# A change to a kernel

A Trainium2 kernel in Tile. Each change is traced through the code before it is run; then its result is given, and at the end why.

## The inputs

From the reference program:

~~~python
D_MODEL = 1024
BATCH = 1
SEQ = 256
DEPTH = 2
N_MIXERS = 4
HEADS_PER_GROUP = 4
GROUP_WIDTH = D_MODEL // N_MIXERS
HD = GROUP_WIDTH // HEADS_PER_GROUP
MIX_WIDTH = N_MIXERS * GROUP_WIDTH
NSA_HEADS = HEADS_PER_GROUP
NSA_CMP_LEN = 32
NSA_CMP_STRIDE = 16
NSA_CMP_HIDDEN = 4 * HD
NSA_SEL_LEN = 64
NSA_TOPK = 16
NSA_WINDOW = 512
DIFF_HEADS = HEADS_PER_GROUP
DIFF_QK_DIM = HD // 2
DIFF_V_DIM = HD
GLA_HEADS = HEADS_PER_GROUP
GLA_DK = HD // 2
GLA_DV = HD
GLA_GATE_RANK = 16
GLA_TAU = 16.0
HG_HEADS = HEADS_PER_GROUP
HG_DK = HD
HG_DV = HD
CHUNK = 64
Q_BLOCK = 128
D_FF = 7 * D_MODEL // 2
N_EXPERTS = 8
TOP_K = 2
D_FF_EXPERT = 7 * D_MODEL // 2
PLE_DIM = 256
EPS = 1e-6
NEG = -1e30
BIG = 1e30
IN_COLS = sum(IN_SPLITS)
kernel_name = 'hybrid_nsa_diff_gla_hgrn2_moe_block'
~~~

The reference program's inputs, by name, type and shape:

~~~text
x: float32 [1, 256, 1024]
p: float32 [2, 1, 256, 256]
norm_attn: float32 [2, 1024]
w_in: float32 [2, 1024, 3228]
w_out: float32 [2, 1024, 1024]
nsa_cmp_pos: float32 [2, 2, 32, 64]
nsa_cmp_w1: float32 [2, 2, 2048, 256]
nsa_cmp_w2: float32 [2, 2, 256, 64]
nsa_qk_gain: float32 [2, 4, 64]
diff_qk_gain: float32 [2, 2, 32]
diff_lambda: float32 [2, 4, 32]
diff_norm: float32 [2, 64]
gla_w_gate2: float32 [2, 16, 128]
gla_b_gate: float32 [2, 128]
gla_norm: float32 [2, 64]
hgrn_lb_logits: float32 [2, 256]
hgrn_norm: float32 [2, 64]
norm_ffn: float32 [2, 1024]
ffn_w_gate: float32 [1, 1024, 3584]
ffn_w_up: float32 [1, 1024, 3584]
ffn_w_down: float32 [1, 3584, 1024]
moe_router: float32 [1, 1024, 8]
moe_w_gate: float32 [1, 8, 1024, 3584]
moe_w_up: float32 [1, 8, 1024, 3584]
moe_w_down: float32 [1, 8, 3584, 1024]
ple_norm: float32 [2, 1024]
ple_w_gate: float32 [2, 1024, 1024]
ple_w_proj: float32 [2, 256, 1024]
~~~

## The kernel

This version passes the check below. Parts that the changes do not touch are left out, as marked.

~~~python
import math
from bisect import bisect
from contextlib import ExitStack, contextmanager
import numpy as np
import concourse.bass as bass
import concourse.tile as tile
from concourse import mybir
from concourse._compat import with_exitstack
F32 = mybir.dt.float32
F32R = mybir.dt.float32r
BF16 = mybir.dt.bfloat16
U8 = mybir.dt.uint8
I32 = mybir.dt.int32
U32 = mybir.dt.uint32
AF = mybir.ActivationFunctionType
ALU = mybir.AluOpType
AX = mybir.AxisListType
P = 128
D = 1024
NK = D // P
DEPTH = 2
EPS = 1e-6
NEG = -1e30
N_EXP = 8
NB = 7
RAW = 2048
PAR = {}
_o = 0
for _n, _w in (("lam", 128), ("dn", 64), ("gn", 64), ("rn", 64), ("lb", 512), ("cg", 6), ("pos", 32),
               ("w2", 256), ("wg2", 128), ("esel", 3 * 10), ("rsel", 3 * 128), ("sel", 64), ("dup", 256), ("hm2", 2),
               ("hm4", 4), ("hm2m", 2), ("hm4m", 4), ("hm4s", 4), ("valid", 2)):
    PAR[_n] = slice(_o, _o + _w)
    _o += _w
NPAR = _o
CF = {}
_o = 0
for _n, _w in (("ident", 128), ("iota", 128), ("iota8", 8), ("fold", 8), ("halves", 64)):
    CF[_n] = slice(_o, _o + _w)
    _o += _w
NCF = _o
CB = {}
# ... lines 42 to 45 left out
NCB = _o
TURNS = ((0, 0), (0, 1), (0, 2), (0, 3), (1, 3), (1, 0), (1, 1), (1, 2))
W = (50.0, 34.0, 20.0, 28.0)
LEVELS = (256, 128, 64, 32, 16, 8, 4, 2)
_L = [("L", n, b) for n in range(4) for b in range(NB)]
_S = [("S", n, b) for n in range(4) for b in range(NB)]
UNITS = _L[:2]
for _n in range(len(_S)):
    UNITS += _S[_n:_n + 1] + _L[_n + 2:_n + 3]
def rank_of(kind, n):
    return n if kind == "S" else n + 3
@with_exitstack
def decoder_trunk(ctx: ExitStack, tc: tile.TileContext, A, out):
    nc = tc.nc
    sb = ctx.enter_context(tc.tile_pool(name="sb", bufs=1))
    ps = ctx.enter_context(tc.tile_pool(name="ps", bufs=1, space=bass.MemoryType.PSUM))
    dr = ctx.enter_context(tc.tile_pool(name="dr", bufs=1, space=bass.MemoryType.DRAM))
    BUFS = {"raw": 4, "hi": 2, "lo": 2, "x": 2, "C": 1, "M": 1, "S2": 6, "S1": 10, "g": 1, "sm": 20,
            "sm2": 4, "d": 2, "c": 4, "e": 2}
    MIXER = {"qn": (2, 4096), "qd": (2, 4096), "ll": (2, 3168), "k2": (3, 2048), "tc": (1, 4608), "A1": (2, 1024),
             "q": (1, 4096), "S8": (4, 8192), "k1": (3, 1024), "par": (1, 4 * NPAR)}
    FFN = ({"raw+": (2, 8192), "hi+": (2, 8192), "lo+": (2, 8192), "x": (2, 8192), "S1+": (4, 1024)},
# ... lines 68 to 72 left out
    def phase_pool(name, bufs):
        with tc.tile_pool(name=name, bufs=1, reuse_waits="tile") as pool:
            for tag, (n, size) in bufs.items():
                count[0] += 1
                pool.tile([P, size // 4], F32, name=f"{tag}_{count[0]}", tag=tag, bufs=n)
            phase.update(pool=pool, bufs={tag: n for tag, (n, _) in bufs.items()})
            turn.update(hi=0, lo=0)
            yield
            phase.clear()
    def T(tag, shape, dt=F32, keep=False):
        count[0] += 1
        name = f"{tag}_{count[0]}"
        if phase and tag + "+" in phase["bufs"] and not keep:
            n = BUFS[tag] + phase["bufs"][tag + "+"]
            turn[tag] = (turn.get(tag, -1) + 1) % n
            if turn[tag] >= BUFS[tag]:
                return phase["pool"].tile(shape, dt, name=name, tag=tag + "+", bufs=n - BUFS[tag])
        if tag in BUFS and (keep or not (phase and tag in phase["bufs"])):
            return sb.tile(shape, dt, name=name, tag=tag, bufs=BUFS[tag])
        return phase["pool"].tile(shape, dt, name=name, tag=tag, bufs=phase["bufs"][tag])
    def PS(tag, shape, dt=F32):
        count[0] += 1
        return ps.tile(shape, dt, name=f"p{tag}_{count[0]}", tag="p" + tag, bufs=BUFS[tag])
    V, S, G, PE = nc.vector, nc.scalar, nc.gpsimd, nc.tensor
    def f(ap):
        return ap.bitcast(F32)
    def act_copy(o, i, scale=1.0):
        return S.activation(o, i, AF.Copy, scale=scale)
    plan = []
    chosen = []
    def expert_tile(name, unit, t):
        kind, n, b = unit
        def at_(e):
            return A[name][e, b, t] if name == "moe_gu" else A[name][e, 2 * b + t]
        if (kind, n) == ("L", 0):
            return at_(0)
        return lambda: at_(bass.ds(chosen[rank_of(kind, n)], 1)).rearrange("e p n -> (e p) n")
    def plan_layer(i):
        c = A["win_c"][i]
# ... lines 112 to 136 left out
    at = [0, 0]
    def known():
        return at[0] < len(plan) and (chosen or not callable(plan[at[0]]))
    def load_next():
        if at[0] < len(plan):
            src = plan[at[0]]
            src = src() if callable(src) else src
            n = src.shape[1]
            t = T("raw", [P, RAW], keep=bisect(ends, at[0]) != bisect(ends, at[1]))
            nc.sync.dma_start(t[:, :n], src)
            ring.append(t[:, :n])
            at[0] += 1
    def pop():
        while known() and (at[0] < at[1] + BUFS["raw"] + phase["bufs"].get("raw+", 0) - 1 or at[0] <= at[1]):
            load_next()
        at[1] += 1
        return ring.pop(0)
    latest = {}
    def split(x, o_hi, o_lo, note=True):
        a = act_copy(o_hi, x)
        b = V.tensor_tensor(o_lo, x, f(o_hi), op=ALU.subtract)
        if note:
            latest.update(act=a, dve=b)
        return a, b
    ready = []
    fence = {}
    def ahead(n, parts=2, keep=False):
        ready.extend([pop_split(parts, keep) for _ in range(n)])
    def hold():
        fence.update(latest)
    def follow(ins, before):
        tc.add_manual_dep(ins.ins, before.ins.name,
                          mybir.DependencyInfo(mybir.DependencyClass.NoSync, mybir.DependencyReason.DATA),
                          reason="order")
    def after(ins, eng):
        if eng in fence:
            follow(ins, fence[eng])
    @contextmanager
    def in_order():
        line.append(None)
        yield
        line.clear()
    line = []
    def pe(ins):
        if line:
            if line[0]:
                follow(ins, line[0])
            line[0] = ins
    def pop_split(parts=2, keep=False):
        if ready:
            return ready.pop(0)
        r = pop()
        n = r.shape[1]
        hi, lo = T("hi", [P, RAW], F32R, keep)[:, :n], T("lo", [P, RAW], F32R, keep)[:, :n]
        for c in range(0, n, n // parts):
            cs = slice(c, c + n // parts)
            a, b = split(r[:, cs], hi[:, cs], lo[:, cs], False)
            after(a, "act")
            after(b, "dve")
        return hi, lo
    def mm3(o, lh, ll, rh, rl, start, stop):
        pe(PE.matmul(o, lh, rh, start=start, stop=False))
        pe(PE.matmul(o, lh, rl, start=False, stop=False))
        pe(PE.matmul(o, ll, rh, start=False, stop=stop))
    def mm(o, l, r, start=True, stop=True):
        pe(PE.matmul(o, l, r, start=start, stop=stop, skip_group_check=True))
    h = sb.tile([P, 2, D], F32, name="h")
    cf = sb.tile([P, NCF], F32, name="cf")
    nc.sync.dma_start(h[:, 0, :], A["x"][0])
    nc.sync.dma_start(cf[:, :P], A["const_f"][:, :P])
    one = sb.tile([P, 1], F32, name="one")
    V.memset(one, 1.0)
    ident = cf[:, CF["ident"]]
    def transpose(o, i):
        pe(PE.transpose(o, i, ident[:i.shape[0], :i.shape[0]]))
    mhalf = sb.tile([P, 8], F32, name="mhalf")
    V.memset(mhalf, -0.5)
    def root(r, x):
        S.activation(r, x, AF.Ln)
        S.activation(r, r, AF.Exp, scale=-0.5)
        V.tensor_tensor(x, x, r, op=ALU.mult)
        V.scalar_tensor_tensor(x, x, -0.5, r, op0=ALU.mult, op1=ALU.mult)
        V.scalar_tensor_tensor(r, x, 1.5, r, op0=ALU.add, op1=ALU.mult)
    def rstd(ss, n, w):
        r = T("sm", [P, w])
        V.tensor_scalar(r[:n], ss[:n], EPS, None, op0=ALU.add)
        G.tensor_tensor(r[:n], r[:n], mhalf[:n, :w], op=ALU.pow)
        return r
    def gain_row(name, i):
        g = T("g", [P, D])
        src = A[name]
        nc.scalar.dma_start(g, bass.AP(tensor=src.tensor, offset=src.offset + i * D, ap=[[0, P], [1, D]]))
        return g
    def norm(g, cn, x, t):
        ss = T("sm", [P, 2])
        for q in range(2):
            cols = slice(q * 512, (q + 1) * 512)
            S.activation(cn[:, t, cols], h[:, t, cols], AF.Square, scale=1.0 / 32.0, accum_out=ss[:, q:q + 1])
        rs = T("sm", [P, 1])
        V.scalar_tensor_tensor(rs, ss[:, 0:1], EPS, ss[:, 1:2], op0=ALU.add, op1=ALU.add)
        G.tensor_tensor(rs, rs, mhalf[:, :1], op=ALU.pow)
        for q in range(2):
            cols = slice(q * 512, (q + 1) * 512)
            V.scalar_tensor_tensor(cn[:, t, cols], h[:, t, cols], rs, g[:, cols], op0=ALU.mult, op1=ALU.mult)
            transposed(cn, t, q, *x)
    def two(keep=False):
        return T("x", [P, NK, 256], F32R, keep), T("x", [P, NK, 256], F32R, keep)
    def transposed(x, t, q, xh, xl):
        pt = PS("e", [P, 4, P])
        for c in range(4):
            transpose(pt[:, c, :], x[:, t, (4 * q + c) * P:(4 * q + c + 1) * P])
        split(pt, xh[:, 4 * q:4 * q + 4, t * P:(t + 1) * P], xl[:, 4 * q:4 * q + 4, t * P:(t + 1) * P])
    g_next = gain_row("norm_attn", 0)
    nc.sync.dma_start(h[:, 1, :], A["x"][1])
    cb = sb.tile([P, NCB], BF16, name="cb")
    msk = sb.tile([P, 7, 64], U8, name="msk")
    identb = cb[:, CB["ident"]]
    router = sb.tile([P, NK * 8], F32, name="router")
# ... lines 255 to 268 left out
    def product_part(acc, q, xh, xl, w=None, ts=(0, 1), k0=0):
        wh, wl = [v.rearrange("p (k n) -> p k n", k=2) for v in w or pop_split()]
        for t in ts:
            for n in range(2):
                for kk in range(2):
                    k = 2 * q + kk - k0
                    o = acc[t][n]
                    begun[id(o)] = (o, begun.get(id(o), (o, 0))[1] + 1)
                    mm3(o, xh[:, k, t * P:(t + 1) * P], xl[:, k, t * P:(t + 1) * P],
                        wh[:, kk, n * 512:(n + 1) * 512], wl[:, kk, n * 512:(n + 1) * 512],
                        begun[id(o)][1] == 1, begun[id(o)][1] == NK)
                yield 1.3
    def now(stream):
        while True:
            try:
                next(stream)
            except StopIteration as e:
                return e.value
# ... lines 287 to 303 left out
    def first_norm(g):
        cn = T("C", [P, 2, D])
        x = two(True)
        ahead(2, keep=True)
        for t in range(2):
            norm(g, cn, x, t)
        return x
    def mixers(i, g_attn, x):
# ... lines 312 to 327 left out
        def t_group():
            acc = [PS("d", [P, 424]) for _ in range(2)]
            for q in range(2):
                yield from t_part(acc, q, (0, 1))
            return acc
        def t_part(acc, q, ts, w=None):
            wh, wl = [v.rearrange("p (k n) -> p k n", k=4) for v in w or pop_split()]
            for kk in range(4):
                for t in ts:
                    k = 4 * q + kk
                    mm3(acc[t], xh[:, k, t * P:(t + 1) * P], xl[:, k, t * P:(t + 1) * P],
                        wh[:, kk, :], wl[:, kk, :], k == 0, k == NK - 1)
                yield 0.55 * len(ts)
        def c_pair():
            wh, wl = pop_split()
            wh = wh.rearrange("p (k n) -> p k n", k=NK)
            wl = wl.rearrange("p (k n) -> p k n", k=NK)
            o = PS("d", [P, 2, 256])
            for c in range(2):
                for k in range(NK):
                    mm3(o[:, c, :], wh[:, k, c * P:(c + 1) * P], wl[:, k, c * P:(c + 1) * P],
                        xh[:, k, :], xl[:, k, :], k == 0, k == NK - 1)
                    if k % 4 == 3:
                        yield 1.3
            return o
# ... lines 353 to 368 left out
        V.tensor_scalar(nsf, nsf, 1.0, None, op0=ALU.add)
# ... lines 370 to 381 left out
        S.activation(ls, ls, AF.Exp, scale=-1.0)
        S.activation(ls, ls, AF.Ln, bias=one)
        V.scalar_tensor_tensor(ls, z, 0.0, ls, op0=ALU.min, op1=ALU.subtract)
# ... lines 385 to 424 left out
        V.tensor_scalar(xk, pst, EPS, None, op0=ALU.add)
# ... lines 426 to 433 left out
        V.tensor_tensor(kn, kn, pr, op=ALU.mult)
# ... lines 435 to 442 left out
        V.tensor_tensor(dk, dk, pr, op=ALU.mult)
# ... lines 444 to 447 left out
        def spread(dst, src, m, n):
            for a in range(n):
                act_copy(dst[:, a, :], src, m[:, a:a + 1])
# ... lines 451 to 468 left out
        def finish(m, t, po):
            osl = mix[:, t, m * 256:(m + 1) * 256].rearrange("p (h d) -> p h d", d=64)
            s2 = T("S1", [P, 4, 64])
            S.activation(s2, po, AF.Square, scale=0.125)
            ss = T("sm", [P, 4])
            V.tensor_reduce(ss, s2, axis=AX.X, op=ALU.add)
            rs = rstd(ss, P, 4)
            if m == 1:
                V.tensor_tensor(osl, po, ngain.unsqueeze(1).to_broadcast([P, 4, 64]), op=ALU.mult)
            else:
                V.tensor_tensor(osl, po, osl, op=ALU.mult)
            V.tensor_tensor(osl, osl, rs.unsqueeze(2).to_broadcast([P, 4, 64]), op=ALU.mult)
        ngain = T("sm2", [P, 64])
        S.mul(ngain, par[:, PAR["dn"]], 1.0 - lam_init)
        def scores(qs, heads, t, ka):
            o = PS("c", [P, len(heads), (t + 1) * P])
            for a, hd in enumerate(heads):
                mm(o[:, a, :], qs[:, hd, t * P:(t + 1) * P], ka[:, :(t + 1) * P], True, False)
                mm(o[:, a, t * P:], identb, cb[:, CB["causal"]], False, True)
            return o
# ... lines 489 to 501 left out
        def turned(t, p, on_act):
            n = p.shape[1]
            pt = PS("c", [P, n, t + 1, P])
            for a in range(n):
                for kb in range(t + 1):
                    transpose(pt[:, a, kb, :], p[:, a, kb * P:(kb + 1) * P])
            s = T("S2", [P, n, t + 1, P])
            if on_act:
                act_copy(s, pt)
            else:
                V.tensor_copy(s, pt)
            return s
        def weighted(po, s, vof):
            for a in range(s.shape[1]):
                for kb in range(s.shape[2]):
                    mm(po[:, a, :], s[:, a, kb, :], vof(a, kb), kb == 0, kb == s.shape[2] - 1)
# ... lines 518 to 556 left out
        def differential(t, c, hs):
# ... lines 558 to 560 left out
            W = T("A1", [P, n, (t + 1) * P])
# ... lines 562 to 580 left out
        V.tensor_reduce(le, lt, axis=AX.X, op=ALU.add)
# ... lines 582 to 584 left out
        V.tensor_scalar(lc, lc, lam_init, None, op0=ALU.add)
        def halves(ap, B):
            return ap.rearrange("p (b s r) -> p b s r", s=2, r=B // 2)
        def decays(c):
            src = slice(268, 396) if c == 0 else slice((c - 1) * P, c * P)
            E = T("S8", [P, 8, 256])
# ... lines 591 to 610 left out
        def head_pair(E, q, d):
            Z = T("S8", [P, 2, 8, P])
# ... lines 613 to 619 left out
            for t in range(2):
                for a in range(2):
                    act_copy(at_[t][:, a, :], ident, d[:, t, a:a + 1])
                for ns in ((7, 6, 5, 4), (3, 2, 1)):
# ... lines 624 to 626 left out
                    for j, n in enumerate(ns):
                        B = LEVELS[n]
# ... lines 629 to 638 left out
        def linear_out(m, at4, vcol, ts=(0, 1)):
            for t in ts:
                po = PS("e", [P, 4, 64])
                for a in range(4):
                    at_ = at4[a // 2]
                    vs = slice(vcol + a * 64, vcol + a * 64 + 64)
                    if t:
                        mm(po[:, a, :], at_[2][:, a % 2, :], Vt[:, 0, vs], True, False)
                    mm(po[:, a, :], at_[t][:, a % 2, :], Vt[:, t, vs], t == 0, True)
                finish(m, t, po)
                yield 1.5
# ... lines 650 to 655 left out
        block = {}
        def compressed():
# ... lines 658 to 662 left out
            for j in range(2):
                for s in range(2):
                    rows = slice(64 * s, 64 * s + 64)
                    srcv = bass.AP(tensor=pd.tensor, offset=pd[rows, j, s:s + 1].offset,
                                   ap=[pd[rows].ap[0], (2, 16), (16, 15)])
                    pos = par[rows, PAR["pos"]][:, j * 16:(j + 1) * 16].unsqueeze(2).to_broadcast([64, 16, 15])
                    V.tensor_tensor(Xc[rows, j, :, :15], srcv, pos, op=ALU.add)
            ph = PS("e", [P, 256])
            for j in range(2):
# ... lines 672 to 754 left out
        def silu(o, x):
            S.activation(o, x, AF.Exp, scale=-1.0)
            G.tensor_scalar(o, o, 1e37, 1.0, op0=ALU.min, op1=ALU.add)
            r = T("S1", [P, 256])
            S.activation(r, o, AF.Ln)
            S.activation(r, r, AF.Exp, scale=-1.0)
            V.tensor_tensor(o, o, r, op=ALU.mult)
            V.scalar_tensor_tensor(o, o, -2.0, r, op0=ALU.add, op1=ALU.mult)
            V.scalar_tensor_tensor(o, o, -1.0, x, op0=ALU.mult, op1=ALU.mult)
        def gain(m, nm):
            sl = mix[:, :, m * 256:(m + 1) * 256].rearrange("p t (h d) -> p t h d", d=64)
            G.tensor_tensor(sl, sl, par[:, PAR[nm]].unsqueeze(1).unsqueeze(1).to_broadcast([P, 2, 4, 64]),
                            op=ALU.mult)
        def softmaxes():
# ... lines 769 to 774 left out
            for n in range(len(units) + 2):
                if n < len(units):
                    u = units[n]
                    if u[0] is nsa_cmp:
                        yield from need("cmp")
                    if u[0] is differential:
                        yield from need("dq")
                        yield from need("T1")
# ... lines 783 to 786 left out
        def linear():
            yield from need("g")
            E = yield from decays(0)
# ... lines 790 to 792 left out
            E = yield from decays(1)
# ... lines 794 to 797 left out
            E = yield from decays(2)
            a1 = yield from head_pair(E, qr[:, 2:4, :], d0[:, :, 6:8])
            return a0, a1
        def need(what):
            while what not in done:
                yield 0
        mx, oacc = {}, []
        def turned_group(q):
            mx[q] = T("S2", [P, 2, 256], F32R), T("S2", [P, 2, 256], F32R)
        def turn_part(q, t):
            pt = PS("d", [P, 2, P])
            for c in range(2):
                transpose(pt[:, c, :], mix[:, t, (2 * q + c) * P:(2 * q + c + 1) * P])
            tk = slice(t * P, (t + 1) * P)
            split(pt, mx[q][0][:, :, tk], mx[q][1][:, :, tk])
        def project(q):
            turned_group(q)
            for t in range(2):
                turn_part(q, t)
            return product_part(oacc, q, *mx[q], k0=2 * q)
        def outputs():
            yield from need("softmaxes")
            yield from need("dense")
            oacc.extend([PS("c", [P, 512]) for _ in range(2)] for _ in range(2))
            yield from project(0)
            yield from project(1)
            yield from need("gla")
            yield from project(2)
        g_ffn = gain_row("norm_ffn", i)
        _, _, at4, _ = weave((dense(), W[0]), (softmaxes(), W[1]), (linear(), W[2]), (outputs(), W[3]))
        w = pop_split()
        def rest(t):
            if 3 not in mx:
                turned_group(3)
            now(linear_out(3, at4, r_i, (t,)))
            turn_part(3, t)
            now(product_part(oacc, 3, *mx[3], w, (t,), k0=6))
        return g_ffn, oacc, rest
    def layer(i, g_attn, x):
        with phase_pool(f"mixers{i}", MIXER):
            given = mixers(i, g_attn, x)
        with phase_pool(f"ffn{i}", FFN[i]):
            return feed_forward(i, *given)
    def feed_forward(i, g_ffn, acc, rest):
        for t in range(2):
            rest(t)
        ahead((3, 2)[i], 4)
        pTh, pTl = [v.rearrange("p (k n) -> p k n", k=2) for v in pop_split()]
        wh, wl = pop_split()
        wh = wh.rearrange("p (k n) -> p k n", k=2)
        wl = wl.rearrange("p (k n) -> p k n", k=2)
        cn, pp = T("C", [P, 2, D]), T("M", [P, 2, D])
        xh, xl = two(True)
        def embed(t):
            for n in range(2):
                o = PS("d", [P, 512])
                for k in range(2):
                    mm3(o, pTh[:, k, t * P:(t + 1) * P], pTl[:, k, t * P:(t + 1) * P],
                        wh[:, k, n * 512:(n + 1) * 512], wl[:, k, n * 512:(n + 1) * 512], k == 0, k == 1)
                act_copy(pp[:, t, n * 512:(n + 1) * 512], o)
        for t in range(2):
            add_to_h(acc, t)
            norm(g_ffn, cn, (xh, xl), t)
            if i == 0:
                embed(t)
            elif t == 0:
                embed(0)
                embed(1)
        hold()
        ahead((2, 1)[i], 4)
        g_ple = gain_row("ple_norm", i)
        if i == 0:
            acc = ffn(xh, xl)
        else:
            acc = None
            moe(cn, xh, xl)
        cn = T("C", [P, 2, D])
        xh, xl = two()
        ahead(*((2, 2), (1, 4))[i])
        for t in range(2):
            if acc:
                add_to_h(acc, t)
            norm(g_ple, cn, (xh, xl), t)
            if t == 0:
                hold()
        g_attn = gain_row("norm_attn", i + 1) if i + 1 < DEPTH else None
        acc = [[PS("c", [P, 512]) for _ in range(2)] for _ in range(2)]
        w = [pop_split() for _ in range(4)]
        with in_order():
            for t, q in TURNS:
                now(product_part(acc, q, xh, xl, w[q], (t,)))
        for t in range(2):
            for n in range(2):
                cols = slice(n * 512, (n + 1) * 512)
                gs = T("S2", [P, 512])
                S.activation(gs, acc[t][n], AF.Sigmoid)
                V.tensor_tensor(gs, gs, pp[:, t, cols], op=ALU.mult)
                V.tensor_tensor(h[:, t, cols], h[:, t, cols], gs, op=ALU.add)
                if i + 1 == DEPTH:
                    nc.sync.dma_start(out[t][:, cols], h[:, t, cols])
        if i + 1 < DEPTH:
            x = first_norm(g_attn)
            follow(S.preload_act_table_set(ACT_SET), latest["act"])
            return x
    def add_to_h(acc, t):
        for n in range(2):
            hs = h[:, t, n * 512:(n + 1) * 512]
            V.tensor_tensor(hs, hs, acc[t][n], op=ALU.add)
    def lower_bound(par):
        l0, l1 = par[:, PAR["lb"]][:, :256], par[:, PAR["lb"]][:, 256:]
        m, p0, lb = (T("S1", [P, 256]) for _ in range(3))
        V.tensor_tensor(m, l0, l1, op=ALU.max)
        V.tensor_tensor(p0, l0, m, op=ALU.subtract)
        S.activation(p0, p0, AF.Exp)
        V.tensor_tensor(lb, l1, m, op=ALU.subtract)
        S.activation(lb, lb, AF.Exp)
        V.tensor_tensor(m, p0, lb, op=ALU.add)
        V.reciprocal(m, m)
        V.tensor_tensor(p0, p0, m, op=ALU.mult)
        V.tensor_tensor(lb, lb, m, op=ALU.mult)
        V.tensor_tensor(lb, p0, lb, op=ALU.add)
        V.tensor_tensor(lb, lb, p0, op=ALU.subtract)
        om = T("S1", [P, 256])
        V.tensor_scalar(om, lb, -1.0, 1.0, op0=ALU.mult, op1=ALU.add)
        return lb, om
    def ffn(xh, xl):
        acc = [[PS("c", [P, 512]) for _ in range(2)] for _ in range(2)]
        pend = []
        def down(n, turns=None):
            w = [[v.rearrange("p (k n) -> p k n", k=2) for v in pop_split()] for _ in range(n)]
            u = [pend.pop(0) for _ in range(2 * n)]
            for t, j in turns or [(t, j) for t in range(2) for j in range(2 * n)]:
                hh, hl = u[j]
                wh, wl = w[j // 2]
                for n in range(2):
                    mm3(acc[t][n], hh[:, t * P:(t + 1) * P], hl[:, t * P:(t + 1) * P],
                        wh[:, j % 2, n * 512:(n + 1) * 512], wl[:, j % 2, n * 512:(n + 1) * 512],
                        done[t] == 0, done[t] == 27)
                done[t] += 1
        done = [0, 0]
        def gate_up():
            wh, wl = pop_split()
            wh = wh.rearrange("p (g k n) -> p g k n", g=2, k=NK)
            wl = wl.rearrange("p (g k n) -> p g k n", g=2, k=NK)
            o = PS("d", [P, 2, 256])
            for g in range(2):
                for k in range(NK):
                    mm3(o[:, g, :], wh[:, g, k, :], wl[:, g, k, :], xh[:, k, :], xl[:, k, :],
                        k == 0, k == NK - 1)
            s = T("S1", [P, 256])
            S.activation(s, o[:, 0, :], AF.Silu)
            V.tensor_tensor(s, s, o[:, 1, :], op=ALU.mult)
            hh, hl = T("S1", [P, 256], F32R), T("S1", [P, 256], F32R)
            split(s, hh, hl)
            pend.append((hh, hl))
        for f2 in range(12):
            gate_up()
            gate_up()
            down(1)
        gate_up()
        gate_up()
        with in_order():
            gate_up()
            gate_up()
            down(2, ((0, 0), (0, 1), (0, 2), (1, 0), (0, 3), (1, 1), (1, 2), (1, 3)))
        return acc
    def moe(cn, xh, xl):
        r2 = T("S1", [P, NK, 16], F32R)
        rt = router.rearrange("p (k e) -> p k e", e=8)
        split(rt, r2[:, :, :8], r2[:, :, 8:])
        pr = PS("e", [16, 256])
        for k in range(NK):
            for n, x in enumerate((xh, xl)):
                mm(pr, r2[:, k, :], x[:, k, :], k + n == 0, k + n == NK)
        prs = T("S1", [16, 256])
        fence["act"] = act_copy(prs, pr)
        lg = PS("e", [P, 2, 8])
        for t in range(2):
            mm(lg[:, t, :], prs[:, t * P:(t + 1) * P], cf[:16, CF["fold"]])
        mx = sb.tile([P, 2, 8], F32, name="mx")
        ix = sb.tile([P, 2, 8], U32, name="ix")
        ixf = sb.tile([P, 2, 8], F32, name="ixf")
        wt = sb.tile([P, 2, 2], F32, name="wt")
        comb = sb.tile([P, 2, 8], F32, name="comb")
        oh = sb.tile([P, 2, 2, 8], F32, name="oh")
        pos = sb.tile([P, 2, 8], F32, name="pos")
        iota8 = cf[:, CF["iota8"]]
        for t in range(2):
            V.max(mx[:, t, :], lg[:, t, :])
            V.max_index(ix[:, t, :], mx[:, t, :], lg[:, t, :])
        V.tensor_copy(ixf, ix)
        G.tensor_tensor(wt[:, :, 1], mx[:, :, 1], mx[:, :, 0], op=ALU.subtract)
        ex = S.activation(wt[:, :, 1], wt[:, :, 1], AF.Exp)
        fence["act"] = S.preload_act_table_set("silu_and_others")
        follow(fence["act"], ex)
        V.tensor_tensor(oh, iota8.unsqueeze(1).unsqueeze(1).to_broadcast([P, 2, 2, 8]),
                        ixf[:, :, :2].unsqueeze(3).to_broadcast([P, 2, 2, 8]), op=ALU.is_equal)
        ohb = sb.tile([P, 2, 8], BF16, name="ohb")
        V.tensor_tensor(ohb, oh[:, :, 0, :], oh[:, :, 1, :], op=ALU.add)
        pp = PS("e", [P, 3, 8])
        tri, ones = cb[:, CB["tri"]], cb[:, CB["ones"]]
        mm(pp[:, 0, :], tri, ohb[:, 0, :])
        mm(pp[:, 1, :], ones, ohb[:, 0, :], True, False)
        mm(pp[:, 1, :], tri, ohb[:, 1, :], False, True)
        mm(pp[:, 2, :], ones, ohb[:, 0, :], True, False)
        mm(pp[:, 2, :], ones, ohb[:, 1, :], False, True)
        V.scalar_tensor_tensor(pos, pp[:, :2, :], 1.0, ohb, op0=ALU.add, op1=ALU.mult)
        most = sb.tile([P, 1], F32, name="most")
        over = sb.tile([P, 1], I32, name="over")
        iota = cf[:, CF["iota"]]
        cnt, key, rank = (sb.tile([P, 8], F32, name=n) for n in ("cnt", "key", "rank"))
        cap = sb.tile([P, 8], F32, name="cap")
        R = N_EXP - 1
        place = sb.tile([P, R, R], F32, name="place")
        pick = sb.tile([P, 2, R, R], F32, name="pick")
        order = sb.tile([P, R], I32, name="order")
        posx, combx = sb.tile([P, 2, R], F32, name="posx"), sb.tile([P, 2, R], F32, name="combx")
        def spread_r(v, n=R):
            return v.unsqueeze(2).to_broadcast([P, n, R])
        def spread_l(v, n=R):
            return v.unsqueeze(1).to_broadcast([P, n, R])
        def in_places(dst, src):
            V.tensor_tensor(pick, place.unsqueeze(1).to_broadcast([P, 2, R, R]),
                            src[:, :, 1:].unsqueeze(2).to_broadcast([P, 2, R, R]), op=ALU.mult)
            V.tensor_reduce(dst, pick, axis=AX.X, op=ALU.add)
        def ranks(before):
            follow(V.tensor_copy(cnt, pp[:, 2, :]), before)
            V.scalar_tensor_tensor(key, cnt, 8.0, iota8, op0=ALU.mult, op1=ALU.add)
            V.tensor_tensor(place, spread_r(key[:, 1:]), spread_l(key[:, 1:]), op=ALU.is_gt)
            V.tensor_reduce(rank[:, 1:], place, axis=AX.X, op=ALU.add)
            V.tensor_tensor(place, spread_l(rank[:, 1:]), spread_r(iota8[:, :R]), op=ALU.is_equal)
            V.tensor_tensor(pick[:, 0], place, spread_l(iota8[:, 1:]), op=ALU.mult)
            V.tensor_reduce(rank[:, 1:], pick[:, 0], axis=AX.X, op=ALU.add)
            V.tensor_copy(order, rank[:, 1:])
            in_places(posx, pos)
            V.memset(cap, 0.0)
            V.tensor_reduce(cap[:, 1:], place[:, 4:, :].rearrange("p r e -> p e r"), axis=AX.X, op=ALU.add)
            V.memset(cap[:, 0:1], 1.0)
            V.tensor_scalar(cap, cap, 64.0, 64.0, op0=ALU.mult, op1=ALU.add)
            V.tensor_tensor(cnt, cnt, cap, op=ALU.is_gt)
            V.tensor_reduce(most, cnt, axis=AX.X, op=ALU.max)
            V.tensor_copy(over, most)
        def weights(before):
            follow(V.tensor_scalar(wt[:, :, 0], wt[:, :, 1], 1.0, None, op0=ALU.add), before)
            V.reciprocal(wt[:, :, 0], wt[:, :, 0])
            V.tensor_tensor(wt[:, :, 1], wt[:, :, 1], wt[:, :, 0], op=ALU.mult)
            for t in range(2):
                V.tensor_scalar(comb[:, t, :], oh[:, t, 0, :], wt[:, t, 0:1], None, op0=ALU.mult)
                V.scalar_tensor_tensor(comb[:, t, :], oh[:, t, 1, :], wt[:, t, 1:2], comb[:, t, :],
                                       op0=ALU.mult, op1=ALU.add)
            in_places(combx, comb)
        sel, xg = {}, {}
        def column(v, vx, kind, n, t):
            r = rank_of(kind, n)
            return v[:, t, 0:1] if (kind, n) == ("L", 0) else vx[:, t, r:r + 1]
        def gather(*places):
            s = T("S2", [P, 2, 256])
            width, at_ = 0, {}
            for kind, n in places:
                w = P if kind == "L" else 64
                at_[kind] = width
                for t in range(2):
                    for c in range(2 if kind == "S" else 1):
                        last = V.tensor_scalar(s[:, t, width + c * w:width + c * w + w], iota[:, :w],
                                               column(pos, posx, kind, n, t), None, op0=ALU.is_equal)
                width += w
            if places[0] == ("L", 0):
                turned_slots(*places[0], s, 0)
                ranks(last)
                weights(last)
            dst = {}
            for kind, n in places:
                if kind == "L":
                    gx = T("x", [P, 2, NK, P], F32R)
                    dst[kind] = gx[:, 0], gx[:, 1]
                else:
                    gx = T("xs", [P, NK, P], F32R)
                    dst[kind] = gx[:, :, :64], gx[:, :, 64:]
                xg[kind, n] = gx
            k = 4 if width <= P else 2
            for q in range(NK // k):
                o = PS("e", [P, k, width])
                for c in range(k):
                    cc = slice((k * q + c) * P, (k * q + c + 1) * P)
                    for t in range(2):
                        mm(o[:, c], cn[:, t, cc], s[:, t, :width], t == 0, t == 1)
                for kind, n in places:
                    w = P if kind == "L" else 64
                    split(o[:, :, at_[kind]:at_[kind] + w], *[v[:, k * q:k * q + k] for v in dst[kind]])
            for kind, n in places:
                if (kind, n) != ("L", 0):
                    turned_slots(kind, n, s, at_[kind])
        def turned_slots(kind, n, s, c0):
            o = PS("e", [P, 2, P])
            for t in range(2):
                transpose(o[:, t, :], s[:, t, c0:c0 + P])
            st = T("S1", [P, 2, P], F32R)
            act_copy(st, o)
            sel[kind, n] = st
        hid, hT, acc = {}, {}, {}
        def products(u, o, lhs, rh, rl, start, stop):
            if u[0] == "L":
                mm3(o, *lhs, rh, rl, start, stop)
            else:
                pe(PE.matmul(o, lhs, rh, start=start, stop=False))
                pe(PE.matmul(o, lhs, rl, start=False, stop=stop))
        def half(u, g):
            gx = xg[u[:2]]
            o = PS("c", [P, 512])
            for q in range(2):
                wh, wl = [v.rearrange("p (k n) -> p k n", k=4) for v in pop_split(2)]
                for kk in range(4):
                    k = 4 * q + kk
                    lhs = (gx[:, 0, k, :], gx[:, 1, k, :]) if u[0] == "L" else gx[:, k, :]
                    products(u, o, lhs, wh[:, kk, :], wl[:, kk, :], k == 0, k == NK - 1)
            if u[0] == "S":
                s = T("S2", [P, 512])
                act_copy(s, o)
                hid.setdefault(u, []).append(s)
            elif g == 0:
                s = T("S2", [P, 512])
                S.activation(s, o, AF.Silu)
                hid[u] = s
            else:
                V.tensor_tensor(hid[u], hid[u], o, op=ALU.mult)
        def turn(u):
            s = hid.pop(u)
            if u[0] == "L":
                pt = PS("e", [P, 4, P])
                for c in range(4):
                    transpose(pt[:, c, :], s[:, c * P:(c + 1) * P])
                hh, hl = T("S2", [P, 4, P], F32R), T("S2", [P, 4, P], F32R)
                split(pt, hh, hl)
                hT[u] = hh, hl
            else:
                pt = PS("e", [P, 2, 4, 64])
                for g in range(2):
                    for c in range(4):
                        mm(pt[:, g, c, :], s[g][:, c * P:(c + 1) * P], cf[:, CF["halves"]])
                a = T("S1", [P, 4, 64])
                S.activation(a, pt[:, 0], AF.Silu)
                V.tensor_tensor(a, a, pt[:, 1], op=ALU.mult)
                hs = T("S2", [P, 4, P], F32R)
                split(a, hs[:, :, :64], hs[:, :, 64:])
                hT[u] = hs
        def down(u):
            p, b = u[:2], u[2]
            if b == 0:
                acc[p] = [PS("d" if u[0] == "L" else "c", [P, 512]) for _ in range(2)]
            for q in range(2):
                wh, wl = [v.rearrange("p (k n) -> p k n", k=2) for v in pop_split(2)]
                for n in range(2):
                    for kk in range(2):
                        c = 2 * q + kk
                        lhs = [v[:, c, :] for v in hT[u]] if u[0] == "L" else hT[u][:, c, :]
                        products(u, acc[p][n], lhs, wh[:, kk, n * 512:(n + 1) * 512],
                                 wl[:, kk, n * 512:(n + 1) * 512], b == 0 and c == 0, b == NB - 1 and c == 3)
            del hT[u]
            if b == NB - 1:
                scatter(p)
        def scatter(p):
            st = sel.pop(p)
            y = []
            for n in range(2):
                y.append((T("S2", [P, 512], F32R), T("S2", [P, 512], F32R)))
                split(acc[p][n], *y[n])
            for t in range(2):
                for n in range(2):
                    o = PS("e", [P, 512])
                    mm(o, st[:, t, :], y[n][0], True, False)
                    mm(o, st[:, t, :], y[n][1], False, True)
                    hs = h[:, t, n * 512:(n + 1) * 512]
                    V.scalar_tensor_tensor(hs, o, column(comb, combx, *p, t), hs, op0=ALU.mult, op1=ALU.add)
        gather(("L", 0))
        ahead(2, 4)
        hold()
        ahead(4, 4)
        chosen.extend(nc.values_load(order[0:1, r:r + 1], engines=[mybir.EngineType.SP], min_val=1, max_val=R)
                      for r in range(R))
        spill(cn, pos, comb, cap, over)
        follow(S.preload_act_table_set("silu_and_others"), fence["act"])
        last = None
        for u in UNITS:
            half(u, 0)
            if last is not None:
                turn(last)
            half(u, 1)
            if u == ("L", 0, 0):
                gather(("S", 0))
            if last is not None:
                down(last)
            if u[0] == "L" and u[2] == 4 and u[1] < 3:
                gather(("L", u[1] + 1), ("S", u[1] + 1))
            last = u
        turn(last)
        done = dict(latest)
        down(last)
        fence.update(done)
    def spill(cn, pos, comb, cap, over):
        iota = cf[:, CF["iota"]]
        rv = nc.values_load(over[0:1, 0:1], min_val=0, max_val=1)
        with tc.If(rv > 0):
            pd = dr.tile([N_EXP, P, 6], F32, name="slots")
            pk = sb.tile([P, N_EXP, 6], F32, name="pk")
            for t in range(2):
                V.tensor_copy(pk[:, :, t], pos[:, t, :])
                V.tensor_copy(pk[:, :, 2 + t], comb[:, t, :])
                V.tensor_copy(pk[:, :, 4 + t], cap)
            nc.sync.dma_start(pd.rearrange("e p c -> p e c"), pk)
            with tc.For_i(0, N_EXP, 1) as e:
                pc = T("sm", [P, 1, 6])
                nc.sync.dma_start(pc, pd[bass.ds(e, 1)].rearrange("e p c -> p e c"))
                pc = pc[:, 0, :]
                s = T("S1", [P, 2, P])
                for t in range(2):
                    V.tensor_scalar(s[:, t, :], iota, pc[:, 4:5], pc[:, t:t + 1], op0=ALU.add, op1=ALU.is_equal)
                xy = T("x", [P, 2, D])
                xg, y = xy[:, 0, :].rearrange("p (k n) -> p k n", k=NK), xy[:, 1, :]
                for q in range(2):
                    o = PS("c", [P, 4, P])
                    for c in range(4):
                        cc = slice((4 * q + c) * P, (4 * q + c + 1) * P)
                        for t in range(2):
                            mm(o[:, c, :], cn[:, t, cc], s[:, t, :], t == 0, t == 1)
                    act_copy(xg[:, 4 * q:4 * q + 4, :], o)
                po = PS("c", [P, 2, P])
                for t in range(2):
                    transpose(po[:, t, :], s[:, t, :])
                sT = T("S1", [P, 2, P])
                act_copy(sT, po)
                acc = [PS("d", [P, 512]) for _ in range(2)]
                for b in range(NB):
                    o = [PS("c", [P, 512]) for _ in range(2)]
                    for g in range(2):
                        for k in range(NK):
                            w = T("S2", [P, 512])
                            nc.sync.dma_start(w, A["moe_gu"][bass.ds(e, 1), b, 2 * g + k // 4, :,
                                                             k % 4 * 512:(k % 4 + 1) * 512]
                                              .rearrange("e p n -> (e p) n"))
                            mm(o[g], xg[:, k, :], w, k == 0, k == NK - 1)
                    sl = T("S2", [P, 512])
                    S.activation(sl, o[0], AF.Silu)
                    V.tensor_tensor(sl, sl, o[1], op=ALU.mult)
                    pt = PS("c", [P, 4, P])
                    for c in range(4):
                        transpose(pt[:, c, :], sl[:, c * P:(c + 1) * P])
                    hT = T("S2", [P, 4, P])
                    act_copy(hT, pt)
                    for c in range(4):
                        for n in range(2):
                            w = T("S2", [P, 512])
                            m = 2 * (c % 2) + n
                            nc.sync.dma_start(w, A["moe_dn"][bass.ds(e, 1), 2 * b + c // 2, :,
                                                             m * 512:(m + 1) * 512]
                                              .rearrange("e p n -> (e p) n"))
                            mm(acc[n], hT[:, c, :], w, b == 0 and c == 0, b == NB - 1 and c == 3)
                for n in range(2):
                    act_copy(y[:, n * 512:(n + 1) * 512], acc[n])
                for t in range(2):
                    for n in range(2):
                        o = PS("c", [P, 512])
                        mm(o, sT[:, t, :], y[:, n * 512:(n + 1) * 512])
                        hs = h[:, t, n * 512:(n + 1) * 512]
                        V.scalar_tensor_tensor(hs, o, pc[:, 2 + t:3 + t], hs, op0=ALU.mult, op1=ALU.add)
    ACT_SET = "natural_log_exp_and_others"
    S.preload_act_table_set(ACT_SET)
    x = None
    for i in range(DEPTH):
        x = layer(i, g_next, x)
T_COLS = ((2460, 2716), (640, 652), (1932, 1948), (448, 512), (576, 640), (1164, 1420), (1676, 1932),
          (1948, 2204), (2716, 2972), (2972, 3228))
C_COLS = ((384, 448), (512, 576), (256, 320), (320, 384), (908, 1164), (0, 256), (652, 908), (1548, 1676),
          (1420, 1548), (2204, 2460))
def _constants():
    r = np.arange(P)
    cf, cm = np.zeros((P, NCF), np.float32), np.zeros((P, NPAR), np.float32)
    cf[:, CF["ident"]] = np.eye(P)
    esel = np.zeros((P, 3, 10), np.float32)
    rsel = np.zeros((P, 3, P), np.float32)
    row = 0
    for c, w in enumerate((64, 32, 32)):
        for b in range(P // w):
            esel[b * w:(b + 1) * w, c, row] = 1.0 / w
            rsel[row, c, b * w:(b + 1) * w] = 1.0
            row += 1
    hm2, hm4 = np.eye(2).repeat(64, 0), np.eye(4).repeat(32, 0)
    cm[:, PAR["hm2"]], cm[:, PAR["hm4"]] = hm2, hm4
    cm[:, PAR["hm2m"]], cm[:, PAR["hm4m"]], cm[:, PAR["hm4s"]] = hm2 / 64.0, hm4 / 32.0, hm4 * 32.0 ** -0.5
    cm[:, PAR["esel"]] = esel.reshape(P, -1)
    cm[:, PAR["rsel"]] = rsel.reshape(P, -1)
    sel = np.zeros((P, 64), np.float32)
    for g in range(4):
        for n in range(15):
            sel[32 * g + n, 32 * (g // 2) + n] = 1.0
    cm[:, PAR["sel"]] = sel
    dup = np.zeros((P, 2, P), np.float32)
    for j in range(2):
        dup[64 * j + r % 64, j, r] = 1.0
    cm[:, PAR["dup"]] = dup.reshape(P, -1)
    cm[:, PAR["valid"]] = (r >= 31)[:, None]
    cf[:, CF["iota"]] = r[None] + 1.0
    cf[:, CF["iota8"]] = np.arange(8)[None]
    cf[:16, CF["fold"]] = np.concatenate([np.eye(8)] * 2)
    cf[:, CF["halves"]] = np.concatenate([np.eye(64)] * 2)
    import ml_dtypes
    cb = np.zeros((P, NCB), np.float32)
    cb[:, CB["ident"]] = np.eye(P)
    cb[:, CB["causal"]] = np.where(r[None] <= r[:, None], 0.0, NEG)
    ok = np.zeros((P, 2, 32), bool)
    for t in range(2):
        for n in range(15):
            ok[:, t, n] = 16 * n + 31 <= t * P + r
    ok[:, 0, 0] = True
    cb[:, CB["cmp"]] = np.where(ok, 0.0, NEG).reshape(P, 64)
    cb[:, CB["tri"]] = r[:, None] < r[None]
    cb[:, CB["ones"]] = 1.0
    cb[:, CB["bd"]] = np.repeat(np.eye(4), 32, 0).repeat(64, 1)
    m = np.zeros((P, 7, 64), np.float32)
    for n, B in enumerate(LEVELS[1:]):
        i = r[r % B >= B // 2]
        m[:, n] = (r[:, None] // B == i[None] // B) & (r[:, None] % B < B // 2)
    def seg(B, tok):
        t = np.zeros((P, P), np.float32)
        for i in range(P):
            g = tok + i
            mid = g // B * B + B // 2
            lo, up = (mid, g) if g >= mid else (g + 1, mid - 1)
            for s in range(max(lo - tok, 0), min(up - tok, P - 1) + 1):
                t[s, i] = 1.0
        return t
    tc_ = np.stack([seg(256, 0)] + [seg(B, 0) for B in LEVELS[1:]] + [seg(256, P)], 1)
    return cf, cm, cb.astype(ml_dtypes.bfloat16), np.concatenate([tc_.reshape(P, -1), m.reshape(P, -1)], 1)
def _layout(x, p, norm_attn, w_in, w_out, nsa_cmp_pos, nsa_cmp_w1, nsa_cmp_w2, nsa_qk_gain, diff_qk_gain,
            diff_lambda, diff_norm, gla_w_gate2, gla_b_gate, gla_norm, hgrn_lb_logits, hgrn_norm, norm_ffn,
            ffn_w_gate, ffn_w_up, ffn_w_down, moe_router, moe_w_gate, moe_w_up, moe_w_down, ple_norm,
            ple_w_gate, ple_w_proj):
    L = DEPTH
    c = np.ascontiguousarray
    o = {"x": c(x.reshape(2, P, D)), "norm_attn": c(norm_attn), "norm_ffn": c(norm_ffn), "ple_norm": c(ple_norm)}
    o["p"] = c(p.reshape(L, 256, 2, P).transpose(0, 3, 2, 1).reshape(L, P, 512))
    wt = np.zeros((L, D, 1696), w_in.dtype)
    n = 0
    for a, b in T_COLS:
        wt[:, :, n:n + b - a] = w_in[:, :, a:b]
        n += b - a
    o["win_t"] = c(wt.reshape(L, 2, 4, P, 4, 424).transpose(0, 4, 1, 3, 2, 5).reshape(L, 8, P, 1696))
    wc = np.concatenate([w_in[:, :, a:b] for a, b in C_COLS], -1)
    o["win_c"] = c(wc.reshape(L, NK, P, 6, 256).transpose(0, 3, 2, 1, 4).reshape(L, 6, P, RAW))
    def pairs(w):
        s = w.shape[:-2]
        return c(np.moveaxis(w.reshape(*s, w.shape[-2] // 256, 2, P, D), -3, -2).reshape(*s, -1, P, RAW))
    o["w_out"] = pairs(w_out)
    o["cmp_w1"] = c(nsa_cmp_w1.reshape(L, 2, 2, 8, P, 256).transpose(0, 1, 2, 4, 3, 5).reshape(L, 4, P, RAW))
    o["ple_gate"] = pairs(ple_w_gate)
    o["ple_proj"] = pairs(ple_w_proj).reshape(L, P, RAW)
    gu = np.stack([ffn_w_gate[0], ffn_w_up[0]])
    o["ffn_gu"] = c(gu.reshape(2, NK, P, 28, P).transpose(3, 2, 0, 1, 4).reshape(28, P, RAW))
    o["ffn_dn"] = pairs(ffn_w_down[0])
    mg = np.empty((N_EXP, NB, 2, 2, P, 4, 512), moe_w_gate.dtype)
    for g, w in enumerate((moe_w_gate[0], moe_w_up[0])):
        mg[:, :, g] = w.reshape(N_EXP, 2, 4, P, NB, 512).transpose(0, 4, 1, 3, 2, 5)
    o["moe_gu"] = mg.reshape(N_EXP, NB, 4, P, RAW)
    o["moe_dn"] = pairs(moe_w_down[0])
    o["const_f"], cm, o["const_b"], o["const_t"] = _constants()
    par = np.stack([cm] * L).astype(x.dtype)
    par[:, :, PAR["lam"]] = diff_lambda.reshape(L, 1, 128)
    par[:, :, PAR["dn"]] = diff_norm[:, None]
    par[:, :, PAR["gn"]] = gla_norm[:, None]
    par[:, :, PAR["rn"]] = hgrn_norm[:, None]
    par[:, :, PAR["lb"]] = hgrn_lb_logits.reshape(1, 1, 512)
    cg = np.zeros((L, P, 6), x.dtype)
    qg = nsa_qk_gain
    cg[:, :, 0] = np.concatenate([qg[:, 0], qg[:, 0]], -1)
    cg[:, :, 1] = np.concatenate([qg[:, 2], qg[:, 3]], -1)
    cg[:, :, 2] = np.concatenate([qg[:, 1], qg[:, 1]], -1)
    cg[:, :, 3] = np.concatenate([diff_qk_gain[:, 0]] * 4, -1)
    cg[:, :, 4] = np.concatenate([diff_qk_gain[:, 1]] * 4, -1)
    par[:, :, PAR["cg"]] = cg
    par[:, :, PAR["pos"]] = nsa_cmp_pos.reshape(L, 2, 16, P).transpose(0, 3, 1, 2).reshape(L, P, 32)
    par[:, :, PAR["w2"]] = nsa_cmp_w2.reshape(L, 2, 2, P, 64).transpose(0, 3, 1, 2, 4).reshape(L, P, 256)
    par[:, :16, PAR["wg2"]] = gla_w_gate2
    par[:, 16, PAR["wg2"]] = gla_b_gate
    o["router"] = c(moe_router[0].reshape(NK, P, 8).transpose(1, 0, 2).reshape(P, 64))
    o["params"] = par
    return o
def kernel(**inputs):
# ... lines 1384 to 1388 left out
    for name, a in ins.items():
        arrays[f"in_{name}_dram"] = a
        args[name] = nc.dram_tensor(f"in_{name}_dram", a.shape, mybir.dt.from_np(a.dtype),
                                    kind="ExternalInput").ap()
    out = nc.dram_tensor("out_0_dram", (2, P, D), F32, kind="ExternalOutput").ap()
    with tile.TileContext(nc, schedule_with_timeline_sim=True) as tc:
# ... lines 1395 to 1398 left out
~~~

## The check

Each version is built for the chip and then run in the instruction-level simulator with its race detector on. The run must end, and the outputs must be finite and agree with the reference within bounds. A version can fail by a data race, a semaphore race, a deadlock, NaN or inf, wrong values, a read of memory that it has not written, or a refusal by the build. The simulator fills memory that was never written with NaN and refuses most reads of bytes that still belong to an earlier tile. Tile gives a tile its slot at its first write; tiles of one tag take their slots in the order in which the code first writes them, while other ready work may be reordered; a deadlock over slots is found when the kernel is built. The race detector takes semaphore waits and drains, with what follows from them, as order. Queue order serves between TensorE's matmuls and transposes, except in the row-tile case below; on another engine it does not order a compute instruction's write after an earlier compute instruction's read, whatever the distance. It also counts as data races, when nothing orders them, two engines on one PSUM bank and 32-partition quadrant, reads included; two matmuls from different row tiles of one tiling mode into one bank and quadrant; and two Pool instructions in which different Q7 cores both read or both write the same 16 partitions, the cores being counted from each operand's start partition. A wait on an engine's compute instruction covers its earlier compute instructions. Most reads of SBUF or PSUM bytes last written under another tensor's name are refused, padding included.

## Change 1, to the kernel above

~~~diff
--- before.py
+++ after.py
@@ -1020,8 +1020,8 @@
             V.tensor_tensor(pick, place.unsqueeze(1).to_broadcast([P, 2, R, R]),
                             src[:, :, 1:].unsqueeze(2).to_broadcast([P, 2, R, R]), op=ALU.mult)
             V.tensor_reduce(dst, pick, axis=AX.X, op=ALU.add)
-        def ranks(before):
-            follow(V.tensor_copy(cnt, pp[:, 2, :]), before)
+        def ranks():
+            V.tensor_copy(cnt, pp[:, 2, :])
             V.scalar_tensor_tensor(key, cnt, 8.0, iota8, op0=ALU.mult, op1=ALU.add)
             V.tensor_tensor(place, spread_r(key[:, 1:]), spread_l(key[:, 1:]), op=ALU.is_gt)
             V.tensor_reduce(rank[:, 1:], place, axis=AX.X, op=ALU.add)
@@ -1037,8 +1037,8 @@
             V.tensor_tensor(cnt, cnt, cap, op=ALU.is_gt)
             V.tensor_reduce(most, cnt, axis=AX.X, op=ALU.max)
             V.tensor_copy(over, most)
-        def weights(before):
-            follow(V.tensor_scalar(wt[:, :, 0], wt[:, :, 1], 1.0, None, op0=ALU.add), before)
+        def weights():
+            V.tensor_scalar(wt[:, :, 0], wt[:, :, 1], 1.0, None, op0=ALU.add)
             V.reciprocal(wt[:, :, 0], wt[:, :, 0])
             V.tensor_tensor(wt[:, :, 1], wt[:, :, 1], wt[:, :, 0], op=ALU.mult)
             for t in range(2):
@@ -1058,13 +1058,11 @@
                 at_[kind] = width
                 for t in range(2):
                     for c in range(2 if kind == "S" else 1):
-                        last = V.tensor_scalar(s[:, t, width + c * w:width + c * w + w], iota[:, :w],
-                                               column(pos, posx, kind, n, t), None, op0=ALU.is_equal)
+                        V.tensor_scalar(s[:, t, width + c * w:width + c * w + w], iota[:, :w],
+                                        column(pos, posx, kind, n, t), None, op0=ALU.is_equal)
                 width += w
             if places[0] == ("L", 0):
                 turned_slots(*places[0], s, 0)
-                ranks(last)
-                weights(last)
             dst = {}
             for kind, n in places:
                 if kind == "L":
@@ -1171,14 +1169,18 @@
         gather(("L", 0))
         ahead(2, 4)
         hold()
+        ranks()
+        weights()
         ahead(4, 4)
         chosen.extend(nc.values_load(order[0:1, r:r + 1], engines=[mybir.EngineType.SP], min_val=1, max_val=R)
                       for r in range(R))
-        spill(cn, pos, comb, cap, over)
-        follow(S.preload_act_table_set("silu_and_others"), fence["act"])
         last = None
         for u in UNITS:
             half(u, 0)
+            if last is None:
+                ahead(4)
+                spill(cn, pos, comb, cap, over)
+                S.preload_act_table_set("silu_and_others")
             if last is not None:
                 turn(last)
             half(u, 1)
~~~

### Trace

1. The hunks.
- Hunk 1: `ranks` loses `before`; `V.tensor_copy(cnt, pp[:, 2, :])` loses its NoSync edge. Touches `pp` (PSUM tag "e", `BUFS["e"] = 2`) and `cnt`.
- Hunk 2: `weights` loses the same edge; touches `wt`, `comb`, `combx`, `pick`.
- Hunk 3: the name `last` is dropped in `gather`; `ranks` and `weights` leave `gather(("L", 0))`.
- Hunk 4: `ranks()` and `weights()` are called after `gather`, `ahead(2, 4)` and `hold()`. `spill` and the table preload move into the `UNITS` loop, after the first `half(u, 0)`, behind a new `ahead(4)`. The preload loses `follow(..., fence["act"])`. Touches tags "hi", "lo", "raw", "c", "d", "e", "S2", "S1", "x", "sm".

2. Removed edges. `follow` records `DependencyClass.NoSync` edges, so no semaphore goes with them. The data dependencies on `pp`, `wt` and `place` stay tracked through the tiles. This alone changes only the schedule.

3. Tag "e" in `moe`, two slots, in the order of first writes: `pr`, `lg`, `pp`, then in `gather(("L", 0))` the `o` of `turned_slots`, then the gather's `o` tiles. With `width` = 128, `k = 4 if width <= P` gives k = 4 and `NK // k` = 2 tiles, o0 and o1, each [128, 4, 128] fp32, 2 KiB, one bank.
- `pr` is freed after `act_copy(prs, pr)`, `lg` after `max_index`.
- `pp` takes a slot and now holds it until `V.tensor_copy(cnt, pp[:, 2, :])`, which is written after all of `gather`.
- Question: can three further tiles pass with one slot left? The transpose tile is freed by `act_copy(st, o)`. o0 is freed by `split(o[:, :, 0:128], ...)`, o1 likewise. Those splits write `gx = T("x", ...)`. None of them reads `cnt`, `order` or `posx`: `column` returns `v[:, t, 0:1]` of `pos` for ("L", 0).
- Slots come from a free pool, so the three cycle through the one slot that `pp` leaves. The copy itself needs only `pp` and `cnt`, and with its edge gone it is ready as soon as the last `mm(pp[:, 2, :], ...)` ends, so it may be scheduled early. No cycle forms on "e".

4. Readers of what `ranks` and `weights` write. `order` is read by `nc.values_load(order[0:1, r:r + 1], ...)`, still written after `ranks()`. `cap`, `over` and `comb` are read in `spill`, later. `posx` is first read in `gather(("S", 0))`, after `half(u, 1)`; `combx` in `scatter`. Every read follows its write in code order. `V.tensor_copy(cnt, pp...)` and `scalar_tensor_tensor(pos, pp[:, :2, :], ...)` are both VectorE reads of that bank, so only one engine reads it.

5. The `ready` list and `ahead`. `ahead` runs `ready.extend([pop_split(parts, keep) for _ in range(n)])`, and `pop_split` begins `if ready: return ready.pop(0)`. So `ahead(n)` pops existing entries first and re-appends them.
- Layer 1 in `feed_forward`: `ahead(2, 4)` fills two, both are popped for `pTh` and `wh`; `ahead(1, 4)` leaves [W0].
- `ahead(2, 4)` in `moe`: pops W0, loads W1; list [W0, W1].
- `ahead(4, 4)`: [W0, W1, W2, W3].
- `half(("L",0,0), 0)` pops W0 and W1; list [W2, W3].
- New `ahead(4)`: pops W2, W3, then `ready` is empty and W4, W5 are split fresh; list [W2, W3, W4, W5]. Since n = 4 exceeds the length 2, the order is kept.
- `half(u, 1)` takes W2, W3; the next unit `("L",0,1)` takes W4, W5. The stream is unchanged.

6. Are W4 and W5 loadable there? `chosen` is filled before the loop, so `known()` holds. `pop` prefetches while `at[0] < at[1] + BUFS["raw"] + raw+ - 1`, so dynamic-address loads are issued before the `If` as well; they need only `order`, written earlier. `plan_layer` is partly left out.

7. Slots of "hi" and "lo" across the `If`. The `If` is scheduled as a unit; if the code around it keeps its written order, all code written before it must obtain slots without any release from code after it. `T` rotates over `n = BUFS[tag] + phase["bufs"][tag + "+"]`; for the printed FFN[0] that is 2 + 2 = 4, turns 0, 1 in `sb` and 2, 3 in the phase pool. FFN[1] is in the lines left out.
- In the passing code W0 to W3 are live over the `If`, four of each tag, and are not read until after it. So at least four slots exist.
- Now W0, W1 are read by the matmuls of `half(u, 0)` before the `If`. With period 4, W4 falls in W0's class and W5 in W1's, and both are released by those matmuls. Four are again live: W2 to W5. The count closes.
- The raw tiles are freed by their splits; the prefetch window formula is the same one that held before.

8. Other tags across the `If`.
- "c", four slots: `half` takes `o = PS("c", [P, 512])`, read by `S.activation(s, o, AF.Silu)` before the `If`, so it is free. `spill` needs `o[0]`, `o[1]` and `pt`, at most three.
- "d": `acc[p]` is first made in `down`, after the `If`; `spill` has both slots.
- "S2", six slots plus any "S2+" in FFN[1]: new is `hid[u] = s`, held over the `If` until `turn`. The gather's `s` is dead after its matmuls and transposes. In `spill` the live set is `sl`, `hT` and the streamed `w`. `hT` is held through eight `w` tiles, each freed by its `mm`. One held outside, `hT`, `sl` and one `w` make four of six. Tiles are first written in code order, each release depending only on earlier code, which leaves the rotation open.
- "S1": `st` and "x": `gx` were live over the `If` before and remain so; `xy` takes the other "x" slot.

9. Accumulation. The group on `half`'s `o` starts at `k == 0` and stops at `k == NK - 1`, all before the `If`. No group is open over it. The Trainium skill page "PSUM — Partial Sum Buffer" says a second start flag in the same bank clears an open group's bits; here none is open, whether or not the branch is taken.

10. Activation tables. The first Silu now runs before the second preload, but `fence["act"] = S.preload_act_table_set("silu_and_others")` was already issued after the `Exp`. `hold()` overwrites the fence entry, not that instruction. The Trainium skill page "ScalarE: Activation LUTs" warns that a function missing from the active set gives wrong values silently, and says a back-end pass normally places a load before any activation needing one. Between `ex` and the Silu only Copy activations are written, and that page puts copy in every set. The second preload, now without an edge, names the same set.

11. `h` in `spill`: its updates `hs` come before any `scatter`, first reached at `b == NB - 1`. Additions keep their order.

12. Weighing. No fault is certain. The riskiest new access is the `ahead(4)` split of W4, W5 before the `If`, closed by `half(u, 0)` reading W0, W1 through `pop_split(2)` ahead of it. Next is `pp` held over `gather`, closed by the independent copy and the free second slot. The residual risk is a slot deadlock that depends on the unprinted FFN[1]. The forecast is a pass.

Verdict before the run: it passes the check (chance of passing: 77 in 100).

### Result

The version deadlocked.

~~~text
DeadlockException: Deadlock detected!
Tile raw_1366_7742 (needed by I-7743, InstDMACopy from kernel.py::146) is waiting for a slot of tag 'raw+' of pool 'ffn1' (bufs=4); all of that tag's slots are held by raw_1097_6650, raw_1112_6756, raw_1115_6794, raw_1118_6806.
Tile S2_1140_7002 (needed by I-6945, BassTileConditionalBlock from kernel.py::1201) is waiting for a slot of tag 'S2' of pool 'sb' (bufs=6); only 1 of that tag's slots is held (by S2_1122_6913), but this control-flow block can't start until as many are free as its body uses.
Tile hi_1359_7701 (needed by I-7703, InstActivation from kernel.py::100) is waiting for a slot of tag 'hi' of pool 'sb' (bufs=2); all of that tag's slots are held by hi_1116_6796, hi_1127_6925.
Tile hi_1362_7721 (needed by I-7723, InstActivation from kernel.py::100) is waiting for a slot of tag 'hi+' of pool 'ffn1' (bufs=2); all of that tag's slots are held by hi_1119_6808, hi_1124_6917.
If the tiles on a line above must be live at the same time, raise bufs= for their tag or give some of them another tag.
  line 1396, in kernel: with tile.TileContext(nc, schedule_with_timeline_sim=True) as tc:
~~~

## Trying a fix

The conditional block of `spill` waits on tag S2 with just one of six slots held, by S2_1122_6913, so its body needs all six. That holder is `hid[u] = s`, created by `half(("L", 0, 0), 0)`, which the change put before `spill`; its last reader is `turn`, after the block. The body creates 26 S2 tiles for each `b`: 16 plus 8 named `w`, one `sl`, one `hT`. Step 8 counted live tiles, four of six, but that does not bound what the block reserves. The raw+, hi and hi+ lines name tiles of later code, likely stuck behind the block. While `hid[u]` is held in "S2" over the block, a repair must leave one slot outside. Moving `spill` past `turn` and `down` would also hold `acc[p]` in "d", so the body's tiles are bounded: two `w`, one `sl`, one `hT`, reused.

~~~diff
--- before.py
+++ after.py
@@ -1229,14 +1229,15 @@
                 act_copy(sT, po)
                 acc = [PS("d", [P, 512]) for _ in range(2)]
+                ws = [T("S2", [P, 512]) for _ in range(2)]
+                sl, hT = T("S2", [P, 512]), T("S2", [P, 4, P])
                 for b in range(NB):
                     o = [PS("c", [P, 512]) for _ in range(2)]
                     for g in range(2):
                         for k in range(NK):
-                            w = T("S2", [P, 512])
+                            w = ws[k % 2]
                             nc.sync.dma_start(w, A["moe_gu"][bass.ds(e, 1), b, 2 * g + k // 4, :,
                                                              k % 4 * 512:(k % 4 + 1) * 512]
                                               .rearrange("e p n -> (e p) n"))
                             mm(o[g], xg[:, k, :], w, k == 0, k == NK - 1)
-                    sl = T("S2", [P, 512])
                     S.activation(sl, o[0], AF.Silu)
                     V.tensor_tensor(sl, sl, o[1], op=ALU.mult)
@@ -1244,9 +1245,8 @@
                     for c in range(4):
                         transpose(pt[:, c, :], sl[:, c * P:(c + 1) * P])
-                    hT = T("S2", [P, 4, P])
                     act_copy(hT, pt)
                     for c in range(4):
                         for n in range(2):
-                            w = T("S2", [P, 512])
+                            w = ws[n]
                             m = 2 * (c % 2) + n
                             nc.sync.dma_start(w, A["moe_dn"][bass.ds(e, 1), 2 * b + c // 2, :,
~~~

The body now creates four S2 tiles, so with `hid[u]` at most five of six slots are needed and the block can start. Tile tracks each rewrite of `ws`, `sl` and `hT` against its earlier readers, and no new space is taken. The risks are a second tag that the first message did not list for the block, and a changed rotation if the unprinted FFN[1] has "S2+". "c" and "d" hold nothing over the block, so a pass is likely. Chance of passing: 80 in 100.

The patched version passed the check.

The run confirms that four `T("S2", ...)` tiles in the body leave room for the one held outside, and that no second tag blocks the `If`; the patched version was not run on a chip. The patch cures the fault and keeps the moved `spill`. It leaves less room for overlap in the body: weight loads now share two tiles, and `sl` and `hT` have one each. A separate tag for the first unit's `hid[u]` would be another place, for 2 KiB more per partition; it was not tried.

## Why change 1 failed

The rule comes from the message: a control-flow block starts only when as many slots of a tag are free as its body uses, less those that tiles it uses already hold (as `cn` does here in "C"). Before the change, the block came ahead of the unit loop, where the gather's `s` was already dead and no "S2" tile spanned it. The body could take every slot, and it built with 26 "S2" tiles for each `b`, so what a block needs of a tag is capped at its `bufs`. After the change `hid[u]` holds one of the six slots until `turn`, so the block cannot start. `turn` cannot come first: it reads `hid[u]` after `half(u, 1)` has multiplied it by `o`, a "c" tile that is first written after the body's "c" tiles.

On a chip. The build stops while the instructions are being ordered, so no program exists and nothing reaches a chip.

The trace in hindsight. Step 8 visited the place and closed it wrongly with "which leaves the rotation open". It assumed, unchecked, that a control-flow block needs only its peak live set. Its "each release depending only on earlier code" is also false for the holder that it had just named: `hid[u]` is released by `turn`, after the block. Step 7 noted that the `If` is scheduled as a unit, but tested only whether the code before the block could get its slots, not what the block needs at its entry.

Step 8's "at most three" for "c" uses the same wrong measure; it did no harm because no "c" tile spans the block. Its "S1" and "x" remarks hold, since the body takes two "S1" tiles and one "x" tile, and the patched version passed with them unchanged. Step 12 tied the residual risk to the unprinted FFN[1], while the pool at fault was `sb`, whose six slots are printed in `BUFS`. Step 7's four "hi" slots match the message.

To carry over. When a `tc.If` or loop block is moved past other code, list each tile newly live across it and compare its tag's free slots with the number of tiles of that tag the body allocates, capped at `bufs`, not with the body's peak live set. Where the body streams through a tag, either keep every holder whose release comes after the block out of that tag, or bound the body by reusing a few tiles.
